# A change to a kernel

A Trainium2 kernel in Tile for eight cores. Each change is traced through the code before it is run; then its result is given, and at the end why.

## The inputs

From the reference program:

~~~python
D_MODEL = 1024
BATCH = 1
SEQ = 1024
DEPTH = 1
POOL_WINDOWS = (2, 4, 8, 16)
POOL_GROUPS = len(POOL_WINDOWS)
POOL_GROUP_DIM = D_MODEL // 8
POOL_WIDTH = POOL_GROUPS * POOL_GROUP_DIM
DN_HEAD_DIM = 128
DN_HEADS = D_MODEL // 128
DN_WIDTH = DN_HEADS * DN_HEAD_DIM
CONV_WIDTH = 4
CHUNK = 64
FFN_HIDDEN = ((8 * D_MODEL // 3) + 127) // 128 * 128
N_SUBLAYERS = 3
RMS_EPS = 1e-6
L2_EPS = 1e-6
MIX_IN_SIZES = (POOL_WIDTH, DN_WIDTH, DN_WIDTH, DN_WIDTH, DN_WIDTH, DN_HEADS, DN_HEADS, D_MODEL, D_MODEL)
MIX_IN_WIDTH = int(sum(MIX_IN_SIZES))
MIX_IN_SPLITS = tuple(int(s) for s in np.cumsum(MIX_IN_SIZES)[:-1])
kernel_name = "hybrid_pool_deltanet_macaron_adaln"
_drawn_inputs = setup_float32
def setup_float32(seed: int = 0) -> dict:
    key = jax.random.key(0)
    ks = jax.random.split(key, 20)
    D, L, F = D_MODEL, DEPTH, FFN_HIDDEN
    def nrm(k, shape, fan_in):
        return jax.random.normal(k, shape, jnp.float32) * fan_in ** -0.5
    x = jax.random.normal(ks[0], (BATCH, SEQ, D), jnp.float32)
    c = jax.random.normal(ks[1], (BATCH, D), jnp.float32)
    ada_w = 0.5 * nrm(ks[2], (L, D, N_SUBLAYERS * 3 * D), D)
    ada_b = 0.01 * jax.random.normal(ks[3], (L, N_SUBLAYERS * 3 * D), jnp.float32)
    norm_g = 1.0 + 0.05 * jax.random.normal(ks[4], (L, N_SUBLAYERS, D), jnp.float32)
    ffn1_w_in = nrm(ks[5], (L, D, 2 * F), D)
    ffn1_w_out = nrm(ks[6], (L, F, D), F)
    ffn2_w_in = nrm(ks[7], (L, D, 2 * F), D)
    ffn2_w_out = nrm(ks[8], (L, F, D), F)
    mix_w_in = nrm(ks[9], (L, D, MIX_IN_WIDTH), D)
    conv_w = nrm(ks[10], (L, CONV_WIDTH, 3 * DN_WIDTH), CONV_WIDTH)
    a_log = jnp.log(jax.random.uniform(ks[11], (L, DN_HEADS), jnp.float32, minval=1.0, maxval=16.0))
    dt = jnp.exp(jax.random.uniform(ks[12], (L, DN_HEADS), jnp.float32,
                                    minval=math.log(1e-3), maxval=math.log(1e-1)))
    dt_bias = dt + jnp.log(-jnp.expm1(-dt))
    dn_norm_g = 1.0 + 0.05 * jax.random.normal(ks[13], (L, DN_HEAD_DIM), jnp.float32)
    pool_w = nrm(ks[14], (L, POOL_GROUPS, POOL_GROUP_DIM, POOL_GROUP_DIM), POOL_GROUP_DIM)
    pool_scale = 1.0 + 0.1 * jax.random.normal(ks[15], (L, POOL_WIDTH), jnp.float32)
    pool_proj = nrm(ks[16], (L, POOL_WIDTH, D), POOL_WIDTH)
    dn_proj = nrm(ks[17], (L, DN_WIDTH, D), DN_WIDTH)
    mix_w_out = nrm(ks[18], (L, D, D), D)
    final_g = 1.0 + 0.05 * jax.random.normal(ks[19], (D,), jnp.float32)
    return {"x": x, "c": c, "ada_w": ada_w, "ada_b": ada_b, "norm_g": norm_g,
            "ffn1_w_in": ffn1_w_in, "ffn1_w_out": ffn1_w_out,
            "ffn2_w_in": ffn2_w_in, "ffn2_w_out": ffn2_w_out,
            "mix_w_in": mix_w_in, "conv_w": conv_w, "a_log": a_log, "dt_bias": dt_bias,
            "dn_norm_g": dn_norm_g, "pool_w": pool_w, "pool_scale": pool_scale,
            "pool_proj": pool_proj, "dn_proj": dn_proj, "mix_w_out": mix_w_out,
            "final_g": final_g}
def setup_float32(seed=0):
    import zlib
    import numpy as np
    out = dict(_drawn_inputs(seed))
    spreads = {}
    factors = {'ada_b': 6.341, 'norm_g': 3.496, 'dn_norm_g': 8.0, 'pool_scale': 3.628}
    for name, (base, spread) in spreads.items():
        noise = np.random.default_rng([zlib.crc32(name.encode()), seed]).standard_normal(out[name].shape)
        drawn = base * np.exp(spread * noise) if base else spread * noise
        out[name] = __import__('jax').numpy.asarray(drawn.astype(out[name].dtype))
    for name, factor in factors.items():
        out[name] = (out[name] * factor).astype(out[name].dtype)
    return out
def setup_inputs():
    return {k: jnp.asarray(v).astype(jnp.bfloat16) for k, v in setup_float32(0).items()}
~~~

## The kernel

This version passes the check below. Parts that the changes do not touch are left out, as marked.

~~~python
import numpy as np
import ml_dtypes
from concourse import mybir
import concourse.bass as bass
AF = mybir.ActivationFunctionType
ALU = mybir.AluOpType
BF = mybir.dt.bfloat16
F32 = mybir.dt.float32
AX = mybir.AxisListType
G8 = [list(range(8))]
ALLC = ("core_a", "core_b", "hbm")
T = 1024
D = 1024
TB = 256
NB = T // TB
NT = TB // 128
HS = 352
MT = [(0, 128), (128, 128), (256, 96)]
EPS = 1e-6
# ... lines 20 to 32 left out
def _const_bf():
    p = np.arange(128)
    ident = np.eye(128, dtype=np.float32)
# ... lines 36 to 42 left out
def _const_f32():
    p = np.arange(128)
    ident = np.eye(128, dtype=np.float32)
# ... lines 46 to 57 left out
def kernel(tc, ins, outs):
    nc = tc.nc
    out = outs[0]
    mm = nc.tensor.matmul
    from contextlib import ExitStack
    with ExitStack() as es:
        P1 = es.enter_context(tc.tile_pool(name="const", bufs=1))
        PB = es.enter_context(tc.tile_pool(name="blk", bufs=1))
        PW = es.enter_context(tc.tile_pool(name="work", bufs=2))
        es0 = ExitStack()
        PX = es.enter_context(tc.tile_pool(name="xch", bufs=2))
        P0 = es0.enter_context(tc.tile_pool(name="start", bufs=1))
        PF = es.enter_context(tc.tile_pool(name="pffn", bufs=2, space=bass.MemoryType.PSUM))
        PP = es.enter_context(tc.tile_pool(name="pmix", bufs=2, space=bass.MemoryType.PSUM))
# ... lines 72 to 77 stand in the diff
        def sml():
            return PS.tile([128, 512], F32, name="sml", tag="sml%d" % par[0])
        def smlb():
            return PS.tile([128, 1024], BF, name="smlb", tag="sml%d" % par[0])
# ... lines 82 to 84 left out
        pid = nc.sync.partition_id()
        MW = TB + 2 * NT
        rows = P0.tile([128, 128], BF, name="rows")
        rows2 = P0.tile([32, 128], BF, name="rows2")
        c1 = P0.tile([1, 128], BF, name="c1")
        idt = P1.tile([128, 128], BF, name="idt")
        cbf = P1.tile([128, 7 * 128], BF, name="cbf")
        cf = P1.tile([128, 3 * 128], F32, name="cf")
        ctab = P1.tile([128, 32], F32, name="ctab")
        adaw = [(P1 if i == 2 else P0).tile([128, n], BF, name="adaw%d" % i) for i, n in enumerate((2048, 4096, 3072))]
# ... lines 95 to 103 stand in the diff
        ppj = P0.tile([128, 4, 128], BF, name="ppj")
        plw = P0.tile([128, 4, 128], BF, name="plw")
        fgo = P1.tile([128, 128], BF, name="fgo")
        hsc = P0.tile([128, 2], BF, name="hsc")
        SYNC = mybir.DependencyInfo(mybir.DependencyClass.Sync, mybir.DependencyReason.DATA)
        hist = []
        PACE = 3
        sq_ = nc.sync.dma_start
        aq_ = nc.scalar.dma_start
        def ld(out, in_, **kw):
            d = nc.sync.dma_start(out=out, in_=in_, **kw)
            if len(hist) >= PACE:
                tc.add_manual_dep(d.ins, hist[-PACE].ins.name, SYNC, reason="paced load")
# ... lines 117 to 133 stand in the diff
            ld(adaw[1][:, 2048:4096], ins["ada_w"][0][:, 4096:6144])
            for pt in range(3):
                ld(rows2[pt * 4:pt * 4 + 4, :], ins["conv_w"][0][:, bass.ds(pid * 128 + pt * 1024, 128)])
# ... lines 137 to 150 left out
            ld(dnp[:], ins["dn_proj"][0].rearrange("(k p) n -> p k n", p=128))
            ld(mxo[:], ins["mix_w_out"][0].rearrange("(k p) n -> p k n", p=128))
            ld(adaw[2][:], ins["ada_w"][0][:, 6144:9216])
# ... lines 154 to 160 stand in the diff
            return cbf[:, 128 * l:128 * (l + 1)]
        identf = cf[:, 0:128]
        upperf = cf[:, 128:256]
        negm = cf[:, 256:384]
        onesb = P1.tile([128, 128], BF, name="onesb")
# ... lines 166 to 172 stand in the diff
        qkvr = P1.tile([128, 3, T + 4], BF, name="qkvr")
        nc.gpsimd.memset(qkvr[:, :, 0:4], 0.0)
        xpT = P1.tile([66, T + 16], F32, name="xpT")
        nc.gpsimd.memset(xpT[:, 0:16], 0.0)
        def rsq(dst, src):
            nc.gpsimd.tensor_tensor(dst, src, nhalf[:, 0:src.shape[-1]], ALU.pow)
        strm = [None]
        def exchange(dst, src, kind, pat, st=None):
            with tc.collective(replica_groups=G8, shared_outs=[dst], sems=1, stream=strm[0]) as cc:
                (recv,) = cc.sems
                inc = cc.remote_dma_broadcast_einops(dst, src, remote_sem=recv, **{kind: pat})
                cc.wait_inc(recv, inc, acquire=[dst])
                return cc.last_trigger
# ... lines 186 to 192 left out
        def silu2(dst, psrc, th):
            nc.scalar.activation(th, psrc, AF.Tanh, scale=0.5)
            nc.vector.scalar_tensor_tensor(dst, th, 1.0, psrc, ALU.add, ALU.mult)
        def send_x(msg, pq, tag):
            sqo = PW.tile([128, TB], BF, name="sqo")
            nc.vector.tensor_tensor(sqo[:], msg[:, 0:TB], msg[:, 0:TB], ALU.mult)
            for tt in range(NT):
                mm(pq[:, tt:tt + 1], lhsT=sqo[:, tt * 128:(tt + 1) * 128], rhs=onesb[:, 0:1], start=True, stop=True)
            nc.vector.tensor_copy(msg[:, TB:MW].bitcast(F32), pq[:, 0:NT])
            xa = (pl[0] if tag == "xb" else PX).tile([128, 8, MW], BF, name=tag)
# ... lines 203 to 208 stand in the diff
        pxv = pxo[:].rearrange("n t (b p) -> n b p t", b=NB)
        xs = []
        for b in range(NB):
            dst = xm[:, b, 0:TB].rearrange("n (p t) -> n p t", t=8)
# ... lines 213 to 220 left out
        pc = smlb()
        nc.tensor.transpose(pc[:, 0:1], c1[:], ident[0:1, 0:1])
        silu2(csf[:], pc[:, 0:1], cth[:])
# ... lines 224 to 230 stand in the diff
            nc.vector.tensor_copy(am[:], pa[:, 0:n])
            ar = P1.tile([128, 8, n], F32, name="ar" + nm)
            trig = exchange(ar[:], am[:], "repeat", "R p f -> S p R f")
# ... lines 234 to 242 left out
        strm[0] = "ada"
# ... lines 244 to 256 left out
        def own_gate(s):
            nc.vector.tensor_mul(tmp8[:], mod[:, s * 24 + 16:s * 24 + 24], ctab[:, 0:8])
            nc.vector.tensor_reduce(hg[:, s:s + 1], tmp8[:], AX.X, ALU.add)
# ... lines 260 to 275 stand in the diff
        brows[0] = fold(w1i[:].rearrange("p k u n -> p k (u n)"), 2 * HS, 0, nc.vector)
        r2T = P1.tile([128, 18], F32, name="r2T")
        cdiag = P1.tile([128, 12, 128], BF, name="cdiag")
        wcomb = P1.tile([64, 8, 128], BF, name="wcomb")
        nalog = P1.tile([128, 1], F32, name="nalog")
        dtb = P1.tile([128, 1], F32, name="dtb")
        dng = r2T[:, 17:18]
        def setup_steps():
            ar1, _ = ada_part(adaw[1], 16, 48, "1")
# ... lines 285 to 311 left out
            nc.scalar.activation(nalog[:], hsc[:, 0:1], AF.Exp)
            nc.vector.tensor_scalar(nalog[:], nalog[:], -1.0, None, ALU.mult)
            nc.vector.tensor_copy(dtb[:], hsc[:, 1:2])
# ... lines 315 to 320 stand in the diff
            own_gate(2)
            nc.vector.tensor_scalar(dg[:, 1, :], ident, hg[:, 2:3], None, ALU.mult)
            brows[2] = fold(w2i[:].rearrange("p k u n -> p k (u n)"), 2 * HS, 2, nc.gpsimd)
            yield
        def ffn_hidden(h, wi, brow):
            act = PW.tile([128, 3, TB], BF, name="act")
            for m, (m0, mn) in enumerate(MT):
                p = ffb()
# ... lines 329 to 338 stand in the diff
            for s2 in range(4):
                po = ffb()
                for u in range(2):
                    s_ = s2 * 2 + u
                    for m, (m0, mn) in enumerate(MT):
                        mm(po[:, u, 0:TB], lhsT=wo[0:mn, m, s_ * 128:(s_ + 1) * 128], rhs=act[0:mn, m, :], start=(m == 0), stop=(m == 2))
                if s2 == 1:
# ... lines 346 to 390 stand in the diff
                for j in range(4):
                    o = t0 + 1 + j
                    mm(p[:, 0:TB], lhsT=cdiag[:, q * 4 + j, :], rhs=qkvr[:, q, o:o + TB], start=(j == 0), stop=(j == 3))
                c_ = PW.tile([128, TB], BF, name="cv%d" % q)
# ... lines 395 to 460 stand in the diff
                nc.vector.tensor_tensor(s2[:], src[:], src[:], ALU.mult)
                for tt in range(NT):
                    mm(pn[:, w_ * NT + tt:w_ * NT + tt + 1], lhsT=s2[:, tt * 128:(tt + 1) * 128], rhs=onesb[:, 0:1], start=True, stop=True)
# ... lines 464 to 468 left out
            nc.vector.tensor_mul(sc[:, IRK, :], n2[:, 0, :], sc[:, RK, :])
            nc.vector.tensor_scalar(rkq, rkq, 0.5, None, ALU.mult)
            nc.vector.tensor_mul(sc[:, BR, :], sc[:, BETA, :], sc[:, RK, :])
# ... lines 472 to 492 stand in the diff
                sl = slice(tt * 128, (tt + 1) * 128)
                mm(pKK[:, sl], lhsT=ks[:, sl], rhs=ks[:, sl], start=True, stop=True)
            pKQ = sml()
            for tt in range(NT):
# ... lines 497 to 507 stand in the diff
                return ml
            m0_ = maskd(0, nc.vector)
            XY = PW.tile([128, 2, NT, 128], BF, name="XY" + P_)
            nc.vector.tensor_tensor(XY[:, 0], ident.unsqueeze(1).broadcast_to([128, NT, 128]), m0_[:], ALU.subtract)
            pX = smlb()
# ... lines 513 to 518 stand in the diff
                for tt in range(NT):
                    mm(pQ[:, tt * 128:(tt + 1) * 128], lhsT=ml[:, tt, :], rhs=XY[:, 1, tt, :], start=True, stop=True)
                Q = PW.tile([128, NT, 128], BF, name="Q" + P_)
# ... lines 522 to 542 stand in the diff
                sl = slice(tt * 128, (tt + 1) * 128)
                pv_ = sml()
                mm(pv_[:, 0:128], lhsT=Y[:, tt, :], rhs=vN[:, tt, :], start=True, stop=False)
# ... lines 546 to 549 left out
                mm(pS[:, 0:128], lhsT=kdN[:, tt, :], rhs=vn[:], start=True, stop=True)
                mm(pO[:, sl], lhsT=Scur[:], rhs=qd[:, sl], start=True, stop=False)
                mm(pO[:, sl], lhsT=vn[:], rhs=KQ[:, tt, :], start=False, stop=True)
# ... lines 553 to 559 stand in the diff
            for tt in range(NT):
                mm(pm[:, tt:tt + 1], lhsT=so[:, tt * 128:(tt + 1) * 128], rhs=onesb[:, 0:1], start=True, stop=True)
            fo = PW.tile([128, NT], F32, name="fo")
# ... lines 563 to 569 left out
            nc.vector.scalar_tensor_tensor(og[:], pO[:, 0:TB], dng, zs[:], ALU.mult, ALU.mult)
            pf = rowbcast(fo, identf)
            ogm = PW.tile([128, TB], BF, name="ogm")
# ... lines 573 to 584 stand in the diff
            m2 = PW.tile([128, TB], BF, name="m2")
            nc.vector.scalar_tensor_tensor(m2[:], tgs[1][:], 1.0, yb[:, 0:TB], ALU.add, ALU.mult)
            mg = PW.tile([128, TB], BF, name="mg")
# ... lines 588 to 594 stand in the diff
            x2 = PW.tile([128, MW], BF, name="x2")
# ... lines 596 to 629 stand in the diff
                for r in range(8):
                    mm(py[:, sl], lhsT=ao[:, r, sl], rhs=dg[:, 1, :], start=(r == 0), stop=False)
                mm(py[:, sl], lhsT=x2[:, sl], rhs=ident, start=False, stop=True)
            ym = PW.tile([128, MW], BF, name="ym")
            nc.vector.tensor_tensor(ym[:, 0:TB].rearrange("p (t d) -> p t d", d=128), py[:, 0:TB].rearrange("p (t d) -> p t d", d=128), fgo[:].unsqueeze(1).broadcast_to([128, NT, 128]), ALU.mult)
            jk = PW.tile([128, 128], BF, name="jk")
            yss = ym[:, TB:MW].bitcast(F32)
            for tt in range(NT):
# ... lines 638 to 644 stand in the diff
            rsq(st[:], st[:])
            for tt in range(NT):
                fo_ = PW.tile([128, 8, 128], BF, name="fin", bufs=1)
# ... lines 648 to 661 stand in the diff
~~~

## The check

Each version is built for the chip and then run in the instruction-level simulator with its race detector on. The run must end, and the outputs must be finite and agree with the reference within bounds. A version can fail by a data race, a semaphore race, a deadlock, NaN or inf, wrong values, a read of memory that it has not written, or a refusal by the build. The simulator fills memory that was never written with NaN and refuses most reads of bytes that still belong to an earlier tile. Tile gives a tile its slot at its first write; tiles of one tag take their slots in the order in which the code first writes them, while other ready work may be reordered; a deadlock over slots is found when the kernel is built. The race detector takes semaphore waits and drains, with what follows from them, as order. Queue order serves between TensorE's matmuls and transposes, except in the row-tile case below; on another engine it does not order a compute instruction's write after an earlier compute instruction's read, whatever the distance. It also counts as data races, when nothing orders them, two engines on one PSUM bank and 32-partition quadrant, reads included; two matmuls from different row tiles of one tiling mode into one bank and quadrant; and two Pool instructions in which different Q7 cores both read or both write the same 16 partitions, the cores being counted from each operand's start partition. A wait on an engine's compute instruction covers its earlier compute instructions. Most reads of SBUF or PSUM bytes last written under another tensor's name are refused, padding included.

## Change 1, to the kernel above

~~~diff
--- before.py
+++ after.py
@@ -72,6 +72,8 @@
         PS = es.enter_context(tc.tile_pool(name="psml", bufs=2, space=bass.MemoryType.PSUM))
         def ffb():
             return PF.tile([128, 2, 256], F32, name="ffb")
+        def ffw():
+            return PF.tile([128, 512], F32, name="ffw", tag="ffb")
         def big():
             return PP.tile([128, 512], F32, name="big")
         par = [0]
@@ -95,9 +97,9 @@
         xo = P0.tile([128, 8, 128], BF, name="xo")
         xm = P1.tile([128, NB, MW], BF, name="xm")
         w1i = P1.tile([128, 8, 2, HS], BF, name="w1i")
-        w1o = P1.tile([128, 3, 1024], BF, name="w1o")
+        w1o = P1.tile([128, 3, 1024], BF, name="w1o", tag="wo")
         w2i = P1.tile([128, 8, 2, HS], BF, name="w2i")
-        w2o = P1.tile([128, 3, 1024], BF, name="w2o")
+        w2o = [None]
         wm = P1.tile([128, 8, 834], BF, name="wm")
         dnp = P1.tile([128, 8, 128], BF, name="dnp")
         mxo = P1.tile([128, 8, 128], BF, name="mxo")
@@ -117,17 +119,18 @@
             hist.append(d)
         sq_(out=xo[:], in_=ins["x"][0].rearrange("(p t) n -> p t n", p=128))
         aq_(out=c1[:], in_=ins["c"][:, :])
-        aq_(out=adaw[0][:], in_=ins["ada_w"][0][:, 0:2048])
+        d_ada0 = aq_(out=adaw[0][:], in_=ins["ada_w"][0][:, 0:2048])
         sq_(out=idt[:], in_=cbf_d[:, 0:128])
         aq_(out=rows[0:72, :], in_=ins["ada_b"][0].rearrange("(a b) -> a b", b=128))
         aq_(out=rows[72:96, :], in_=ins["norm_g"][0].rearrange("s (a b) -> (s a) b", b=128))
         wv = ins["ffn1_w_in"][0].rearrange("(k p) n -> p k n", p=128)
         sq_(out=w1i[:, :, 0, :], in_=wv[:, :, bass.ds(pid * HS, HS)])
+        d_w11 = sq_(out=w1i[:, :, 1, :], in_=wv[:, :, bass.ds(pid * HS + 2816, HS)])
+        tc.add_manual_dep(d_w11.ins, d_ada0.ins.name, SYNC, reason="paced load")
+        def load_wo(dst, src):
+            ld(dst[:, 0:2, :], src[0:256, :].rearrange("(m p) n -> p m n", p=128))
+            ld(dst[0:96, 2, :], src[256:352, :])
         def loads():
-            ld(w1i[:, :, 1, :], wv[:, :, bass.ds(pid * HS + 2816, HS)])
-            def load_wo(dst, src):
-                ld(dst[:, 0:2, :], src[0:256, :].rearrange("(m p) n -> p m n", p=128))
-                ld(dst[0:96, 2, :], src[256:352, :])
             load_wo(w1o, ins["ffn1_w_out"][0])
             ld(ctab[:], ct_d[bass.ds(pid, 1), :].partition_broadcast(128))
             ld(adaw[1][:, 0:2048], ins["ada_w"][0][:, 2048:4096])
@@ -154,7 +157,6 @@
             w2v = ins["ffn2_w_in"][0].rearrange("(k p) n -> p k n", p=128)
             ld(w2i[:, :, 0, :], w2v[:, :, bass.ds(pid * HS, HS)])
             ld(w2i[:, :, 1, :], w2v[:, :, bass.ds(pid * HS + 2816, HS)])
-            load_wo(w2o, ins["ffn2_w_out"][0])
             ld(fgo[:], ins["final_g"][bass.ds(pid * 128, 128)].unsqueeze(0).partition_broadcast(128))
         ident = idt[:]
         def lmask(l):
@@ -166,7 +168,7 @@
         nc.gpsimd.memset(onesb[:], 1.0)
         nhalf = P1.tile([128, 8], F32, name="nhalf")
         nc.gpsimd.memset(nhalf[:], -0.5)
-        onerow = P1.tile([1, TB], BF, name="onerow")
+        onerow = P1.tile([128, TB], BF, name="onerow")
         nc.gpsimd.memset(onerow[:], 1.0)
         S = P1.tile([128, 128], BF, name="S")
         nc.gpsimd.memset(S[:], 0.0)
@@ -203,6 +205,24 @@
             exchange(xa[:].bitcast(F32), msg.bitcast(F32), "repeat", "R p f -> S p R f")
             return xa
         pl = [None]
+        def rowbcast(vec, idm):
+            pb = sml()
+            for tt in range(NT):
+                mm(pb[:, tt * 128:(tt + 1) * 128], lhsT=vec[:, tt:tt + 1].broadcast_to([128, 128]), rhs=idm, start=True, stop=True)
+            return pb
+        def norm_mod(xa):
+            st = PW.tile([128, NT], F32, name="st")
+            sb_ = PW.tile([128, NT], BF, name="stb")
+            nc.vector.tensor_reduce(st[:], xa[:, :, TB:MW].bitcast(F32).rearrange("p r t -> p t r"), AX.X, ALU.add)
+            nc.gpsimd.tensor_scalar(st[:], st[:], 1.0 / D, EPS, ALU.mult, ALU.add)
+            rsq(sb_[:], st[:])
+            pb = rowbcast(sb_, ident)
+            rb = PW.tile([128, TB], BF, name="rb")
+            nc.scalar.activation(rb[:], pb[:, 0:TB], AF.Copy)
+            for k4 in range(2):
+                ks_ = slice(k4 * 4, k4 * 4 + 4)
+                nc.vector.tensor_tensor(xa[:, ks_, 0:TB], xa[:, ks_, 0:TB], rb[:].unsqueeze(1).broadcast_to([128, 4, TB]), ALU.mult)
+            return xa
         pxo = PF.tile([128, 8, 128], BF, name="pxo", tag="ffb")
         for t in range(8):
             nc.tensor.transpose(pxo[:, t, :], xo[:, t, :], ident)
@@ -224,7 +244,7 @@
         nc.vector.tensor_scalar(csil[:], csf[:], 0.5, None, ALU.mult)
         def ada_part(aw, lo, hi, nm):
             n = hi - lo
-            pa = sml()
+            pa = ffw()
             for j in range(n):
                 mm(pa[:, j:j + 1], lhsT=aw[:, j * 128:(j + 1) * 128], rhs=csil[:], start=True, stop=True)
             am = P1.tile([128, n], F32, name="am" + nm)
@@ -260,16 +280,23 @@
             nc.vector.tensor_scalar(hg[:, s:s + 1], hg[:, s:s + 1], 0.5 if s == 1 else 0.25, None, ALU.mult)
         def fold(w, n, s, eng):
             nc.vector.tensor_copy(shb[:, s, :], mod[:, s * 24:s * 24 + 8])
-            br = P1.tile([1, n], BF, name="brow%d" % s)
+            br = P1.tile([128, n], BF, name="brow%d" % s, tag="brow%d" % (s % 2))
+            nc.gpsimd.memset(br[:], 0.0)
             h_ = n // 2
-            pb0, pb1 = sml(), sml()
+            pb0, pb1 = ffw(), ffw()
             for k in range(8):
                 for c0, pb in ((0, pb0), (h_, pb1)):
                     mm(pb[0:1, 0:h_], lhsT=shb[:, s, k:k + 1], rhs=w[:, k, c0:c0 + h_], start=(k == 0), stop=(k == 7))
                 eng.tensor_scalar(w[:, k, :], w[:, k, :], gA[:, s, k:k + 1], 0.0, ALU.mult, ALU.add)
-            nc.scalar.activation(br[:, 0:h_], pb0[0:1, 0:h_], AF.Copy)
-            nc.scalar.activation(br[:, h_:n], pb1[0:1, 0:h_], AF.Copy)
+            nc.scalar.activation(br[0:1, 0:h_], pb0[0:1, 0:h_], AF.Copy)
+            nc.scalar.activation(br[0:1, h_:n], pb1[0:1, 0:h_], AF.Copy)
             return br
+        hs = {}
+        def run_norm(b):
+            strm[0], par[0] = "blk%d" % b, b % 2
+            hs[b] = norm_mod(xs[b])
+        run_norm(0)
+        strm[0] = "ada"
         ada_fin(ar0, 0, 16)
         mk_gA(0)
         brows = [None] * 3
@@ -315,6 +342,8 @@
             es0.close()
             pl[0] = es.enter_context(tc.tile_pool(name="late", bufs=2, reuse_waits="tile"))
             yield
+            w2o[0] = P1.tile([128, 3, 1024], BF, name="w2o", tag="wo")
+            load_wo(w2o[0], ins["ffn2_w_out"][0])
             ar2, _ = ada_part(adaw[2], 48, 72, "2")
             ada_fin(ar2, 48, 72)
             mk_gA(2)
@@ -329,10 +358,11 @@
                 for u in range(2):
                     for k in range(8):
                         mm(p[0:mn, u, 0:TB], lhsT=wi[:, k, u, m0:m0 + mn], rhs=h[:, k, 0:TB], start=(k == 0), stop=False)
-                    mm(p[0:mn, u, 0:TB], lhsT=brow[0:1, u * HS + m0:u * HS + m0 + mn], rhs=onerow[0:1, :], start=False, stop=True)
+                    mm(p[0:mn, u, 0:TB], lhsT=brow[:, u * HS + m0:u * HS + m0 + mn], rhs=onerow[:], start=False, stop=True)
                 sg = PW.tile([128, TB], F32, name="sg")
                 silu2(sg[0:mn, :], p[0:mn, 0, 0:TB], sg[0:mn, :])
                 nc.vector.tensor_tensor(act[0:mn, m, :], sg[0:mn, :], p[0:mn, 1, 0:TB], ALU.mult)
+                yield
             return act
         def ffn_out(act, wo):
             ai = PW.tile([128, 8, TB], BF, name="a2i")
@@ -346,45 +376,70 @@
                     nc.vector.tensor_copy(ai[:, s2 * 2:s2 * 2 + 2, :], po[:])
                 else:
                     nc.scalar.activation(ai[:, s2 * 2:s2 * 2 + 2, :], po[:], AF.Copy)
+                if s2 % 2:
+                    yield
             ao = PW.tile([128, 8, TB], BF, name="a2o")
             exchange(ao[:], ai[:], "rearrange", "R p S f -> S p R f")
             return ao
-        def rowbcast(vec, idm):
-            pb = sml()
-            for tt in range(NT):
-                mm(pb[:, tt * 128:(tt + 1) * 128], lhsT=vec[:, tt:tt + 1].broadcast_to([128, 128]), rhs=idm, start=True, stop=True)
-            return pb
-        def norm_mod(xa):
-            st = PW.tile([128, NT], F32, name="st")
-            sb_ = PW.tile([128, NT], BF, name="stb")
-            nc.vector.tensor_reduce(st[:], xa[:, :, TB:MW].bitcast(F32).rearrange("p r t -> p t r"), AX.X, ALU.add)
-            nc.gpsimd.tensor_scalar(st[:], st[:], 1.0 / D, EPS, ALU.mult, ALU.add)
-            rsq(sb_[:], st[:])
-            pb = rowbcast(sb_, ident)
-            rb = PW.tile([128, TB], BF, name="rb")
-            nc.scalar.activation(rb[:], pb[:, 0:TB], AF.Copy)
-            for k4 in range(2):
-                ks_ = slice(k4 * 4, k4 * 4 + 4)
-                nc.vector.tensor_tensor(xa[:, ks_, 0:TB], xa[:, ks_, 0:TB], rb[:].unsqueeze(1).broadcast_to([128, 4, TB]), ALU.mult)
-            return xa
-        def mixer(b, x1, xa):
+        BX, DX, MX, MX1 = {}, {}, {}, {}
+        S_state = [S]
+        ra, rb_ = {}, {}
+        def stage_b1(b):
             t0 = b * TB
             P_ = "%d" % (b % 2)
+            x1, xa = ra[b]
             h = norm_mod(xa)
+            yield
             bm = brows[1]
             PL = pl[0]
             def proj(c0, rows_):
                 p = big()
                 for k in range(8):
                     mm(p[0:rows_, 0:TB], lhsT=wm[:, k, c0:c0 + rows_], rhs=h[:, k, 0:TB], start=(k == 0), stop=False)
-                mm(p[0:rows_, 0:TB], lhsT=bm[0:1, c0:c0 + rows_], rhs=onerow[0:1, :], start=False, stop=True)
+                mm(p[0:rows_, 0:TB], lhsT=bm[:, c0:c0 + rows_], rhs=onerow[:], start=False, stop=True)
                 return p
             px = proj(768, 66)
             nc.vector.tensor_copy(xpT[:, 16 + t0:16 + t0 + TB], px[0:66, 0:TB])
+            yield
+            pba = sml()
+            for tt in range(NT):
+                nc.tensor.transpose(pba[:, 2 * tt:2 * tt + 2], xpT[64:66, 16 + t0 + tt * 128:16 + t0 + (tt + 1) * 128], identf[64:66, 64:66])
+            sc = PW.tile([128, 16, NT], F32, name="sc", bufs=4)
+            pbv = pba[:, 0:2 * NT].rearrange("p (t c) -> p c t", c=2)
+            BETA, AX_, SP, GG, RK, RQ, BR, BRR, IRK, EG, EKD, NEK, KD, TMP, QSC, NGC = range(16)
+            nc.scalar.activation(sc[:, BETA, :], pbv[:, 0, :], AF.Tanh, scale=0.5)
+            nc.vector.tensor_scalar(sc[:, BETA, :], sc[:, BETA, :], 1.0, 0.5, ALU.add, ALU.mult)
+            nc.vector.tensor_scalar(sc[:, AX_, :], pbv[:, 1, :], dtb[:, 0:1], None, ALU.add)
+            nc.vector.scalar_tensor_tensor(sc[:, TMP, :], sc[:, AX_, :], -1.0, sc[:, AX_, :], ALU.mult, ALU.max)
+            nc.scalar.activation(sc[:, SP, :], sc[:, TMP, :], AF.Exp, scale=-1.0)
+            nc.scalar.activation(sc[:, SP, :], sc[:, SP, :], AF.Ln, bias=1.0)
+            nc.vector.scalar_tensor_tensor(sc[:, SP, :], sc[:, AX_, :], 0.0, sc[:, SP, :], ALU.max, ALU.add)
+            nc.vector.tensor_scalar(sc[:, GG, :], sc[:, SP, :], nalog[:, 0:1], None, ALU.mult)
             for q in (1, 0, 2):
                 p = proj(q * 128, 128)
                 dst = qkvr[:, q, 4 + t0:4 + t0 + TB]
                 nc.scalar.activation(dst, p[:, 0:TB], AF.Copy)
+                yield
+            pR = sml()
+            for tt in range(NT):
+                mm(pR[:, tt * 128:(tt + 1) * 128], lhsT=sc[:, GG, tt:tt + 1].broadcast_to([128, 128]), rhs=upperf, start=True, stop=True)
+            pG = sml()
+            mm(pG[:, 0:NT], lhsT=upperf, rhs=sc[:, GG, :], start=True, stop=True)
+            nc.vector.tensor_copy(sc[:, NGC, :], pG[:, 0:NT])
+            rlast = PW.tile([128, NT], F32, name="rlast")
+            nc.vector.tensor_copy(rlast[:], pR[:, 0:TB].rearrange("p (t c) -> p t c", c=128)[:, :, 127])
+            nc.vector.tensor_sub(sc[:, EKD, :], rlast[:], sc[:, NGC, :])
+            dT = PW.tile([128, TB], F32, name="dT")
+            for tt in range(NT):
+                nc.vector.scalar_tensor_tensor(dT[:, tt * 128:(tt + 1) * 128], pR[:, tt * 128:(tt + 1) * 128], sc[:, NGC, tt:tt + 1], negm, ALU.subtract, ALU.min)
+            DT = PW.tile([128, TB], BF, name="DT")
+            eR = PW.tile([128, TB], BF, name="eR")
+            eL = PW.tile([128, NT], F32, name="eL", bufs=4)
+            nc.scalar.activation(DT[:], dT[:], AF.Exp)
+            nc.scalar.activation(eR[:], pR[:, 0:TB], AF.Exp)
+            nc.scalar.activation(eL[:], rlast[:], AF.Exp)
+            nc.scalar.activation(sc[:, EG, :], sc[:, NGC, :], AF.Exp)
+            nc.scalar.activation(sc[:, EKD, :], sc[:, EKD, :], AF.Exp)
             cv = []
             for q in (1, 0, 2):
                 p = big()
@@ -395,66 +450,8 @@
                 th = PW.tile([128, TB], F32, name="th")
                 silu2(c_[:], p[:, 0:TB], th[:])
                 cv.append(c_)
+                yield
             ks, qs, vs = cv
-            pz = proj(384, 128)
-            zs = PW.tile([128, TB], BF, name="zs")
-            th = PW.tile([128, TB], F32, name="th")
-            silu2(zs[:], pz[:, 0:TB], th[:])
-            xw = 16 + TB
-            base = xpT[0:64, t0:t0 + xw]
-            pa = PB.tile([64, 16 + TB], F32, name="pa")
-            pb_ = PB.tile([64, 16 + TB], F32, name="pb_")
-            nc.gpsimd.tensor_tensor(pa[:, 1:xw], base[:, 1:xw], base[:, 0:xw - 1], ALU.add)
-            nc.vector.scalar_tensor_tensor(pb_[:, 3:xw], pa[:, 1:xw - 2], ctab[0:64, 8:9], pa[:, 3:xw], ALU.mult, ALU.add)
-            nc.vector.scalar_tensor_tensor(pa[:, 7:xw], pb_[:, 3:xw - 4], ctab[0:64, 9:10], pb_[:, 7:xw], ALU.mult, ALU.add)
-            nc.vector.scalar_tensor_tensor(pb_[:, 15:xw], pa[:, 7:xw - 8], ctab[0:64, 10:11], pa[:, 15:xw], ALU.mult, ALU.add)
-            if b == 0:
-                nc.gpsimd.tensor_mul(pb_[:, 16:32], pb_[:, 16:32], ctab[0:64, 12:28])
-            pld = PW.tile([64, TB], BF, name="pld")
-            nc.vector.scalar_tensor_tensor(pld[:], pb_[:, 16:xw], ctab[0:64, 11:12], base[:, 16:xw], ALU.mult, ALU.subtract)
-            pall = PX.tile([64, 8, TB], BF, name="pall")
-            exchange(pall[:], pld[:], "repeat", "R p f -> S p R f")
-            tgs = []
-            for q in (4, 5):
-                pg = proj(q * 128, 128)
-                tg = PW.tile([128, TB], BF, name="tg%d" % q)
-                nc.scalar.activation(tg[:], pg[:, 0:TB], AF.Tanh, scale=0.5)
-                tgs.append(tg)
-            yield
-            pba = sml()
-            for tt in range(NT):
-                nc.tensor.transpose(pba[:, 2 * tt:2 * tt + 2], xpT[64:66, 16 + t0 + tt * 128:16 + t0 + (tt + 1) * 128], identf[64:66, 64:66])
-            sc = PW.tile([128, 16, NT], F32, name="sc")
-            pbv = pba[:, 0:2 * NT].rearrange("p (t c) -> p c t", c=2)
-            BETA, AX_, SP, GG, RK, RQ, BR, BRR, IRK, EG, EKD, NEK, KD, TMP, QSC, NGC = range(16)
-            nc.scalar.activation(sc[:, BETA, :], pbv[:, 0, :], AF.Tanh, scale=0.5)
-            nc.vector.tensor_scalar(sc[:, BETA, :], sc[:, BETA, :], 1.0, 0.5, ALU.add, ALU.mult)
-            nc.vector.tensor_scalar(sc[:, AX_, :], pbv[:, 1, :], dtb[:, 0:1], None, ALU.add)
-            nc.vector.scalar_tensor_tensor(sc[:, TMP, :], sc[:, AX_, :], -1.0, sc[:, AX_, :], ALU.mult, ALU.max)
-            nc.scalar.activation(sc[:, SP, :], sc[:, TMP, :], AF.Exp, scale=-1.0)
-            nc.scalar.activation(sc[:, SP, :], sc[:, SP, :], AF.Ln, bias=1.0)
-            nc.vector.scalar_tensor_tensor(sc[:, SP, :], sc[:, AX_, :], 0.0, sc[:, SP, :], ALU.max, ALU.add)
-            nc.vector.tensor_scalar(sc[:, GG, :], sc[:, SP, :], nalog[:, 0:1], None, ALU.mult)
-            pR = sml()
-            for tt in range(NT):
-                mm(pR[:, tt * 128:(tt + 1) * 128], lhsT=sc[:, GG, tt:tt + 1].broadcast_to([128, 128]), rhs=upperf, start=True, stop=True)
-            pG = sml()
-            mm(pG[:, 0:NT], lhsT=upperf, rhs=sc[:, GG, :], start=True, stop=True)
-            nc.vector.tensor_copy(sc[:, NGC, :], pG[:, 0:NT])
-            rlast = PW.tile([128, NT], F32, name="rlast")
-            nc.vector.tensor_copy(rlast[:], pR[:, 0:TB].rearrange("p (t c) -> p t c", c=128)[:, :, 127])
-            nc.vector.tensor_sub(sc[:, EKD, :], rlast[:], sc[:, NGC, :])
-            dT = PW.tile([128, TB], F32, name="dT")
-            for tt in range(NT):
-                nc.vector.scalar_tensor_tensor(dT[:, tt * 128:(tt + 1) * 128], pR[:, tt * 128:(tt + 1) * 128], sc[:, NGC, tt:tt + 1], negm, ALU.subtract, ALU.min)
-            DT = PW.tile([128, TB], BF, name="DT")
-            eR = PW.tile([128, TB], BF, name="eR")
-            eL = PW.tile([128, NT], F32, name="eL")
-            nc.scalar.activation(DT[:], dT[:], AF.Exp)
-            nc.scalar.activation(eR[:], pR[:, 0:TB], AF.Exp)
-            nc.scalar.activation(eL[:], rlast[:], AF.Exp)
-            nc.scalar.activation(sc[:, EG, :], sc[:, NGC, :], AF.Exp)
-            nc.scalar.activation(sc[:, EKD, :], sc[:, EKD, :], AF.Exp)
             pn = sml()
             for w_, src in ((0, ks), (1, qs)):
                 s2 = PW.tile([128, TB], BF, name="s2" + P_)
@@ -472,21 +469,32 @@
             nc.vector.tensor_mul(sc[:, BRR, :], sc[:, BR, :], sc[:, RK, :])
             nc.vector.tensor_scalar(sc[:, NEK, :], sc[:, EG, :], -1.0, None, ALU.mult)
             nc.vector.tensor_mul(sc[:, KD, :], sc[:, EKD, :], sc[:, RK, :])
+            pz = proj(384, 128)
+            zs = PW.tile([128, TB], BF, name="zs", bufs=4)
+            th = PW.tile([128, TB], F32, name="th")
+            silu2(zs[:], pz[:, 0:TB], th[:])
+            yield
             pk = smlb()
             for tt in range(NT):
                 nc.tensor.transpose(pk[:, tt * 128:(tt + 1) * 128], ks[:, tt * 128:(tt + 1) * 128], ident)
             pv = smlb()
             for tt in range(NT):
                 nc.tensor.transpose(pv[:, tt * 128:(tt + 1) * 128], vs[:, tt * 128:(tt + 1) * 128], ident)
-            neK = PW.tile([128, NT, 128], BF, name="neK")
-            kdN = PW.tile([128, NT, 128], BF, name="kdN")
-            vN = PW.tile([128, NT, 128], BF, name="vN")
+            neK = PW.tile([128, NT, 128], BF, name="neK", bufs=4)
+            kdN = PW.tile([128, NT, 128], BF, name="kdN", bufs=4)
+            vN = PW.tile([128, NT, 128], BF, name="vN", bufs=4)
             for tt in range(NT):
                 sl = slice(tt * 128, (tt + 1) * 128)
                 nc.scalar.activation(neK[:, tt, :], pk[:, sl], AF.Copy, scale=sc[:, NEK, tt:tt + 1])
                 nc.vector.tensor_scalar(kdN[:, tt, :], pk[:, sl], sc[:, KD, tt:tt + 1], None, ALU.mult)
                 nc.vector.tensor_scalar(vN[:, tt, :], pv[:, sl], sc[:, IRK, tt:tt + 1], None, ALU.mult)
-            qd = PW.tile([128, TB], BF, name="qd")
+            tgs = []
+            pg = proj(512, 128)
+            tg = PW.tile([128, TB], BF, name="tg4")
+            nc.scalar.activation(tg[:], pg[:, 0:TB], AF.Tanh, scale=0.5)
+            tgs.append(tg)
+            yield
+            qd = PW.tile([128, TB], BF, name="qd", bufs=4)
             nc.vector.tensor_tensor(qd[:], qs[:], eR[:], ALU.mult)
             pKK = sml()
             for tt in range(NT):
@@ -497,11 +505,37 @@
                 sl = slice(tt * 128, (tt + 1) * 128)
                 mm(pKQ[:, sl], lhsT=ks[:, sl], rhs=qs[:, sl], start=True, stop=True)
             Bm = PW.tile([128, NT, 128], BF, name="Bm")
-            KQ = PW.tile([128, NT, 128], BF, name="KQ")
+            KQ = PW.tile([128, NT, 128], BF, name="KQ", bufs=4)
             for tt in range(NT):
                 sl = slice(tt * 128, (tt + 1) * 128)
                 nc.vector.scalar_tensor_tensor(Bm[:, tt, :], pKK[:, sl], sc[:, BRR, tt:tt + 1], DT[:, sl], ALU.mult, ALU.mult)
                 nc.vector.scalar_tensor_tensor(KQ[:, tt, :], pKQ[:, sl], sc[:, RK, tt:tt + 1], DT[:, sl], ALU.mult, ALU.mult)
+            xw = 16 + TB
+            base = xpT[0:64, t0:t0 + xw]
+            pa = PB.tile([64, 16 + TB], F32, name="pa")
+            pb_ = PB.tile([64, 16 + TB], F32, name="pb_")
+            nc.gpsimd.tensor_tensor(pa[:, 1:xw], base[:, 1:xw], base[:, 0:xw - 1], ALU.add)
+            nc.vector.scalar_tensor_tensor(pb_[:, 3:xw], pa[:, 1:xw - 2], ctab[0:64, 8:9], pa[:, 3:xw], ALU.mult, ALU.add)
+            nc.vector.scalar_tensor_tensor(pa[:, 7:xw], pb_[:, 3:xw - 4], ctab[0:64, 9:10], pb_[:, 7:xw], ALU.mult, ALU.add)
+            nc.vector.scalar_tensor_tensor(pb_[:, 15:xw], pa[:, 7:xw - 8], ctab[0:64, 10:11], pa[:, 15:xw], ALU.mult, ALU.add)
+            if b == 0:
+                nc.gpsimd.tensor_mul(pb_[:, 16:32], pb_[:, 16:32], ctab[0:64, 12:28])
+            pld = PW.tile([64, TB], BF, name="pld")
+            nc.vector.scalar_tensor_tensor(pld[:], pb_[:, 16:xw], ctab[0:64, 11:12], base[:, 16:xw], ALU.mult, ALU.subtract)
+            pall = PX.tile([64, 8, TB], BF, name="pall")
+            exchange(pall[:], pld[:], "repeat", "R p f -> S p R f")
+            pg = proj(640, 128)
+            tg = PW.tile([128, TB], BF, name="tg5", bufs=4)
+            nc.scalar.activation(tg[:], pg[:, 0:TB], AF.Tanh, scale=0.5)
+            tgs.append(tg)
+            BX[b] = (sc, Bm, KQ, neK, kdN, vN, qd, zs, tgs, eL, pall, x1)
+            yield
+        def stage_d(b):
+            P_ = "%d" % (b % 2)
+            t0 = b * TB
+            PL = pl[0]
+            BETA, AX_, SP, GG, RK, RQ, BR, BRR, IRK, EG, EKD, NEK, KD, TMP, QSC, NGC = range(16)
+            sc, Bm, KQ, neK, kdN, vN, qd, zs, tgs, eL, pall, x1 = BX[b]
             def maskd(l, eng):
                 ml = PW.tile([128, NT, 128], BF, name="ml" + P_)
                 eng.tensor_tensor(ml[:], Bm[:], lmask(l).unsqueeze(1).broadcast_to([128, NT, 128]), ALU.mult)
@@ -513,6 +547,7 @@
             for tt in range(NT):
                 nc.tensor.transpose(pX[:, tt * 128:(tt + 1) * 128], XY[:, 0, tt, :], ident)
             nc.scalar.activation(XY[:, 1].rearrange("p a b -> p (a b)"), pX[:, 0:TB], AF.Copy)
+            yield
             for l in range(1, 7):
                 ml = maskd(l, nc.gpsimd)
                 pQ = sml()
@@ -522,21 +557,31 @@
                 nw = 2 if l < 6 else 1
                 pXY = sml()
                 mm(pXY[:, 0:nw * TB], lhsT=ident, rhs=XY[:, 0:nw].rearrange("p w a b -> p (w a b)"), start=True, stop=False)
-                nc.vector.tensor_scalar(Q[:].rearrange("p a b -> p (a b)"), pQ[:, 0:TB], -1.0, None, ALU.mult)
+                nc.scalar.activation(Q[:].rearrange("p a b -> p (a b)"), pQ[:, 0:TB], AF.Copy, scale=-1.0)
                 nmm = nw * NT
                 for i_ in range(nmm):
                     tt = i_ % NT
                     l_, r_ = (Q[:, tt, :], XY[:, 0, tt, :]) if i_ < NT else (XY[:, 0, tt, :], Q[:, tt, :])
                     mm(pXY[:, i_ * 128:(i_ + 1) * 128], lhsT=l_, rhs=r_, start=False, stop=(i_ == nmm - 1))
                 XYn = PW.tile([128, 2, NT, 128], BF, name="XY" + P_)
-                nc.scalar.activation(XYn[:, 0:nw].rearrange("p w a b -> p (w a b)"), pXY[:, 0:nw * TB], AF.Copy)
+                nc.vector.tensor_copy(XYn[:, 0].rearrange("p a b -> p (a b)"), pXY[:, 0:TB])
+                if l < 6:
+                    nc.scalar.activation(XYn[:, 1].rearrange("p a b -> p (a b)"), pXY[:, TB:2 * TB], AF.Copy)
                 XY = XYn
+                yield
             Y = XY[:, 0]
             pW = sml()
             for tt in range(NT):
                 mm(pW[:, tt * 128:(tt + 1) * 128], lhsT=neK[:, tt, :], rhs=Y[:, tt, :], start=True, stop=True)
             WT = PW.tile([128, NT, 128], BF, name="WT")
             evac(WT[:].rearrange("p a b -> p (a b)"), pW[:, 0:TB])
+            ya = big()
+            for r in range(8):
+                mm(ya[:, 0:TB], lhsT=wcomb[:, r, :], rhs=pall[:, r, :], start=(r == 0), stop=(r == 7))
+            m1 = PW.tile([128, TB], BF, name="m1", bufs=4)
+            nc.vector.scalar_tensor_tensor(m1[:], tgs[0][:], 1.0, ya[:, 0:TB], ALU.add, ALU.mult)
+            MX1[b] = m1
+            yield
             pO = sml()
             Scur = S_state[0]
             for tt in range(NT):
@@ -553,7 +598,8 @@
                 Sn = PW.tile([128, 128], BF, name="Sn" + P_)
                 nc.vector.scalar_tensor_tensor(Sn[:], Scur[:], eL[:, tt:tt + 1], pS[:, 0:128], ALU.mult, ALU.add)
                 Scur = Sn
-            S_state[0] = Scur
+                S_state[0] = Scur
+                yield
             so = PW.tile([128, TB], BF, name="so")
             nc.scalar.activation(so[:], pO[:, 0:TB], AF.Square)
             pm = sml()
@@ -573,12 +619,11 @@
             nc.vector.tensor_tensor(ogm[:], og[:], pf[:, 0:TB], ALU.mult)
             oall = PL.tile([128, 8, TB], BF, name="oall")
             exchange(oall[:], ogm[:], "repeat", "R p f -> S p R f")
-            yield
-            ya = big()
-            for r in range(8):
-                mm(ya[:, 0:TB], lhsT=wcomb[:, r, :], rhs=pall[:, r, :], start=(r == 0), stop=(r == 7))
-            m1 = PW.tile([128, TB], BF, name="m1")
-            nc.vector.scalar_tensor_tensor(m1[:], tgs[0][:], 1.0, ya[:, 0:TB], ALU.add, ALU.mult)
+            DX[b] = oall
+            yield
+        def stage_m(b):
+            PL = pl[0]
+            tgs, x1, oall, m1 = BX[b][8], BX[b][11], DX[b], MX1[b]
             yb = big()
             for r in range(8):
                 mm(yb[:, 0:TB], lhsT=dnp[:, r, :], rhs=oall[:, r, :], start=(r == 0), stop=(r == 7))
@@ -588,7 +633,10 @@
             nc.vector.tensor_add(mg[:], m1[:], m2[:])
             mall = PL.tile([128, 8, TB], BF, name="mall", bufs=1)
             exchange(mall[:], mg[:], "repeat", "R p f -> S p R f")
-            yield
+            MX[b] = mall
+            yield
+        def stage_x2(b):
+            x1, mall = BX[b][11], MX[b]
             px2 = big()
             for r in range(8):
                 mm(px2[:, 0:TB], lhsT=mxo[:, r, :], rhs=mall[:, r, :], start=(r == 0), stop=(r == 7))
@@ -596,34 +644,40 @@
             nc.vector.scalar_tensor_tensor(x2[:, 0:TB], px2[:, 0:TB], hg[:, 1:2], x1[:, 0:TB], ALU.mult, ALU.add)
             rb_[b] = (x2, send_x(x2[:], px2[:, TB:TB + NT], "xb"))
             yield
-        S_state = [S]
-        ra, rb_ = {}, {}
-        def stage_a(b):
+        def stage_a1(b):
             t0 = b * TB
-            act = ffn_hidden(norm_mod(xs[b]), w1i, brows[0])
+            if b not in hs:
+                hs[b] = norm_mod(xs[b])
+                yield
+            act = yield from ffn_hidden(hs[b], w1i, brows[0])
             if b + 2 < NB:
                 strm[0] = "blk%d" % (b + 2)
                 next(stage_x(b + 2))
                 strm[0] = "blk%d" % b
-            ao = ffn_out(act, w1o)
-            yield
+            A1X[b] = yield from ffn_out(act, w1o)
+        A1X = {}
+        def stage_a2(b):
+            t0 = b * TB
+            ao = A1X[b]
             px1 = big()
             for r in range(8):
                 mm(px1[:, 0:TB], lhsT=dg[:, 0, :], rhs=ao[:, r, :], start=(r == 0), stop=False)
             mm(px1[:, 0:TB], lhsT=ident, rhs=xm[:, b, 0:TB], start=False, stop=True)
-            x1 = PW.tile([128, MW], BF, name="x1", bufs=3)
+            x1 = PW.tile([128, MW], BF, name="x1", bufs=4)
             evac(x1[:, 0:TB], px1[:, 0:TB])
             ra[b] = (x1, send_x(x1[:], px1[:, TB:TB + NT], "xa"))
             yield
-        def stage_b(b):
-            yield from mixer(b, *ra[b])
-        def stage_c(b):
+        def stage_c1(b):
             x2, xa2 = rb_[b]
             t0 = b * TB
             h3 = norm_mod(xa2)
-            act = ffn_hidden(h3, w2i, brows[2])
-            ao = ffn_out(act, w2o)
-            yield
+            yield
+            act = yield from ffn_hidden(h3, w2i, brows[2])
+            C1X[b] = yield from ffn_out(act, w2o[0])
+        C1X, C2X = {}, {}
+        def stage_c2(b):
+            x2 = rb_[b][0]
+            ao = C1X[b]
             py = big()
             for tt in range(NT):
                 sl = slice(tt * 128, (tt + 1) * 128)
@@ -638,7 +692,11 @@
                 nc.scalar.activation(jk[:], py[:, tt * 128:(tt + 1) * 128], AF.Square, accum_out=yss[:, tt:tt + 1])
             yall = pl[0].tile([128, 8, MW], BF, name="yall", bufs=1)
             exchange(yall[:].bitcast(F32), ym[:].bitcast(F32), "repeat", "R p f -> S p R f")
-            yield
+            C2X[b] = yall
+            yield
+        def stage_c3(b):
+            t0 = b * TB
+            yall = C2X[b]
             st = PW.tile([128, NT], F32, name="st")
             nc.vector.tensor_reduce(st[:], yall[:, :, TB:MW].bitcast(F32).rearrange("p r t -> p t r"), AX.X, ALU.add)
             nc.gpsimd.tensor_scalar(st[:], st[:], 1.0 / D, EPS, ALU.mult, ALU.add)
@@ -648,14 +706,41 @@
                 nc.vector.tensor_scalar(fo_[:], yall[:, :, tt * 128:(tt + 1) * 128], st[:, tt:tt + 1], None, ALU.mult)
                 nc.sync.dma_start(out=out[0, t0 + tt * 128:t0 + (tt + 1) * 128, :], in_=fo_[:].rearrange("p r d -> p (r d)"))
             yield
-        gens = {"s": setup_steps()}
-        order = ("a0 s a1 a0 a2 s a1 s b0 a3 a2 b0 b1 a3 s b1 b0 b2 b0 b2 b1 c0 b1 b3 c0 b3 b2 c1 c0 b2 c1 c2 b3 c1 b3 c2 c3 c2 c3 c3").split()
-        for o in order:
-            if o == "s":
-                strm[0], par[0] = "ada", 1
-            else:
+        sgen = setup_steps()
+        STG = {"a": stage_a1, "A": stage_a2, "b": stage_b1, "d": stage_d, "m": stage_m, "x": stage_x2, "c": stage_c1, "C": stage_c2, "F": stage_c3}
+        def steps(names):
+            for o in names.split():
+                if o == "s":
+                    strm[0], par[0] = "ada", 1
+                    next(sgen)
+                    yield
+                    continue
                 b = int(o[1])
-                strm[0], par[0] = "blk%d" % b, b % 2
-            if o not in gens:
-                gens[o] = {"a": stage_a, "b": stage_b, "c": stage_c}[o[0]](b)
-            next(gens[o])
+                g = STG[o[0]](b)
+                while True:
+                    strm[0], par[0] = "blk%d" % b, b % 2
+                    try:
+                        next(g)
+                    except StopIteration:
+                        break
+                    yield
+        def run(g, n=10 ** 6):
+            for _ in range(n):
+                if next(g, 0) == 0:
+                    return False
+            return True
+        def weave(d0, d1, fill, per):
+            g0, g1, gf = steps(d0), steps(d1), steps(fill)
+            i = 0
+            live = True
+            while live:
+                live = next(g0, 0) != 0
+                if i >= 2:
+                    live = (next(g1, 0) != 0) or live
+                i += 1
+                run(gf, per)
+            run(gf)
+        run(steps("a0 s a1 A0 a2 A1 s s b0 b1"))
+        weave("d0", "d1", "a3 A2 s b2 A3 b3", 2)
+        weave("d2", "d3", "m0 m1 x0 x1 c0 c1 C0 C1", 1)
+        run(steps("m2 F0 m3 x2 F1 x3 c2 c3 C2 C3 F2 F3"))
~~~

### Trace

1. Inventory, in diff order.
- `ffw` is a [128,512] F32 tile on PF tag "ffb"; `w1o` and `w2o` share P1 tag "wo" (bufs=1).
- `w1i[:, :, 1, :]` loads early with a Sync edge on `d_ada0`; `load_wo` moves out of `loads`; the `w2o` load moves into the last setup step.
- `onerow` and `br` get 128 partitions; `brow0`/`brow2` share a tag; `ada_part` and `fold` use `ffw`.
- `rowbcast` and `norm_mod` move up; `run_norm(0)` is added.
- Yields are added to the FFN; the mixer splits into b, d, m, x; a and c are split too. Several tiles get bufs=4.
- Q negation goes to ScalarE; the XYn copy is split between VectorE and ScalarE.
- `weave` replaces the order list.

2. PSUM size. `ffb` is 2*256*4 = 2048 B, `ffw` 512*4 = 2048 B, `pxo` 8*128*2 = 2048 B. PF 2, PP 2 and PS 2+2 banks make 8. `fold` holds both PF slots through pb0 and pb1 with h_ = 352 or 417 columns, and evacuates them before its step ends. `ffn_hidden` and `ffn_out` consume p and po before each new yield, so no FFN holds a PF slot across a setup step.

3. Bias rows. Does a K=128 matmul read unwritten rows of br? `nc.gpsimd.memset(br[:], 0.0)` writes all rows under br's own name, then ScalarE writes row 0. The `onerow` memset covers 128 partitions. The sum is row 0 times 1 plus zeros. The result is the same bias, and all columns read lie inside n.

4. Shared "wo". Does the w2o load overwrite w1o too early? The first `run` consumes three `s` steps; the fourth follows `a3 A2`, and `w2o[0] = P1.tile(...)` follows a yield after `es0.close()`. The old list also has four `s`, although the earlier yields lie in left-out lines. a3's `ffn_out(act, w1o)` is therefore traced before w2o's first write, and its release precedes it. Row tail 96..127 of m=2 is unwritten, but reads use `wo[0:mn, m, ...]` with mn = 96. brow2 likewise follows a3's hidden layer, the last reader of brow0.

5. Early DMA. `d_w11` waits on `d_ada0`, which is on the other issuing queue and waits for nothing later. It no longer enters hist, so pacing shifts by one entry with no cycle.

6. `run_norm(0)`: nhalf, onesb, ident and `norm_mod` are defined above it. The lines that append to xs are left out; the old first a0 read xs[0] after this point, so the exact position of its producer cannot be seen.

7. Weave one by hand. d has 11 yields: XY, six levels, m1, two recurrence trips, end. d0 step k runs at i = k-1, and d1 step k at i = k+1. Fill steps 2i+1 and 2i+2 follow: a3 is 1-6, A2 is 7, s is 8, b2 is 9-19, A3 is 20, b3 is 21-31.

8. State order. `Scur = S_state[0]` runs in step 9: d0 at i=8, with its second update at i=9; d1 reads at i=10. d1 thus receives d0's final Sn. d2 and d3 repeat that distance.

9. Two-deep tiles. tg4 of b2 is at fill 18 (i=8) and d0's m1 reads tg4(b0) at i=7. Bm(b2) is at fill 19 (i=9) and d0's last mask at i=6. pall(b2) is at i=9 and d0's ya at i=7. tg4(b3) is at fill 30, long after d1's m1 at i=9. sc, KQ, neK, kdN, vN, qd, zs, eL, tg5, x1 and m1 have 4 slots for 4 blocks. oall(d2) comes after m0.

10. sml slots. pO now stays live across yields, and b2 shares parity 0 with d0. pR and pG are both needed at once (dT reads pR with NGC from pG), so pO, pR and pG together would want three slots. Does that happen? For b2 the pair is at fill 14 (i=6), before d0's pO at i=8. For b3 it is at fill 26 (i=12), and d1's last step runs in i=12 ahead of the fill. They do not overlap in trace order.

11. At fill 18 pk and pv meet d0's pO. pv waits for pk's release; pk's readers neK and kdN need only pk and sc. At fill 19 pKK and pKQ meet it too: Bm for both tt needs only pKK, sc and DT, so pKK can free. Ready work may be reordered, which makes these delays and no cycle. pn, pba and the norm broadcasts need one slot each.

12. One-deep late tiles. The fill is `m0 m1 x0 x1`, and mall has bufs=1: mall(1) is written in code before x0 reads mall(0). Is that a deadlock? x0's px2 needs mxo, mall(0) and a big slot; m1's yb frees its slot through m2, before mall(1). Nothing in px2 needs mall(1), so it is ready, runs ahead and frees the slot. Across cores mall(0) is already sent, so no core needs mall(1) to finish reading it.

13. The same holds for yall: C1 writes yall(1) before F0 is traced. F0 needs yall(0), st and fo_, none from C1's exchange. m3 before x2, x3 after it, and C3 before F2 repeat the shape. All rest on ready work being moved past a blocked collective; how a collective's instructions queue is not printed. This is the weakest place.

14. XYn split. VectorE reads columns 0..255 and ScalarE 256..511 of one bank. The Trainium skill's PSUM page makes even two reads on one bank and quadrant a collision, but Tile serialises two engines on one bank within a tensor. At l=6 only half 0 is written, and afterwards only `XY[:, 0]` is read. `activation(..., scale=-1.0)` of PSUM into bf16 SBUF is legal for ScalarE.

15. Moved reads. The pba transpose reads xpT[64:66] after px's copy writes all 66 rows. base needs the preceding 16 columns, from b-1 or the memset; b blocks run in order. c0 and c1 use xb slots, and C0 and C1 x2 slots, released before x2(2) is written.

16. Space. Extra copies of five 512 B tiles, zs, tg5, m1, x1, sc and eL add about 9 KiB; sharing w2o (6144 B) and brow2 (1408 B) returns about 7.4 KiB. The total cannot be formed from the printed lines.

17. Weighing. No certain fault appears. The riskiest access is the bufs=1 write of mall(1)/yall(1) ahead of the earlier tile's reader; it closes because `mm(px2[:, 0:TB], lhsT=mxo..., rhs=mall...)` and F0 depend on nothing after it. A pass is forecast, with a slot deadlock as the main alternative.

Verdict before the run: it passes the check (chance of passing: 70 in 100).

### Result

The version passed the check.

## Why change 1 passed

A near version deadlocked:

~~~text
concourse.bass_interp.DeadlockException: Deadlock detected!
Tile sc_1679 (needed by I-1680, InstActivation from kernel.py::409) is waiting for a slot of tag 'sc' (without tag= or offset=, a tile's tag is its name) of pool 'work' (bufs=2); all of that tag's slots are held by sc_1110, sc_896.
Tile zs_1882 (needed by I-1885, InstTensorScalarPtr from kernel.py::198) is waiting for a slot of tag 'zs' (without tag= or offset=, a tile's tag is its name) of pool 'work' (bufs=2); all of that tag's slots are held by zs_1013, zs_1227.
If the tiles on a line above must be live at the same time, raise bufs= for their tag or give some of them another tag.
[cut]
~~~

From that version to this one (the hunks that bear on the fault; 5 others are left out):

~~~diff
--- before.py
+++ after.py
@@ -404,5 +405,5 @@
             for tt in range(NT):
                 nc.tensor.transpose(pba[:, 2 * tt:2 * tt + 2], xpT[64:66, 16 + t0 + tt * 128:16 + t0 + (tt + 1) * 128], identf[64:66, 64:66])
-            sc = PW.tile([128, 16, NT], F32, name="sc")
+            sc = PW.tile([128, 16, NT], F32, name="sc", bufs=4)
             pbv = pba[:, 0:2 * NT].rearrange("p (t c) -> p c t", c=2)
             BETA, AX_, SP, GG, RK, RQ, BR, BRR, IRK, EG, EKD, NEK, KD, TMP, QSC, NGC = range(16)
@@ -434,5 +435,5 @@
             DT = PW.tile([128, TB], BF, name="DT")
             eR = PW.tile([128, TB], BF, name="eR")
-            eL = PW.tile([128, NT], F32, name="eL")
+            eL = PW.tile([128, NT], F32, name="eL", bufs=4)
             nc.scalar.activation(DT[:], dT[:], AF.Exp)
             nc.scalar.activation(eR[:], pR[:, 0:TB], AF.Exp)
@@ -470,5 +471,5 @@
             nc.vector.tensor_mul(sc[:, KD, :], sc[:, EKD, :], sc[:, RK, :])
             pz = proj(384, 128)
-            zs = PW.tile([128, TB], BF, name="zs")
+            zs = PW.tile([128, TB], BF, name="zs", bufs=4)
             th = PW.tile([128, TB], F32, name="th")
             silu2(zs[:], pz[:, 0:TB], th[:])
@@ -480,7 +481,7 @@
             for tt in range(NT):
                 nc.tensor.transpose(pv[:, tt * 128:(tt + 1) * 128], vs[:, tt * 128:(tt + 1) * 128], ident)
-            neK = PW.tile([128, NT, 128], BF, name="neK")
-            kdN = PW.tile([128, NT, 128], BF, name="kdN")
-            vN = PW.tile([128, NT, 128], BF, name="vN")
+            neK = PW.tile([128, NT, 128], BF, name="neK", bufs=4)
+            kdN = PW.tile([128, NT, 128], BF, name="kdN", bufs=4)
+            vN = PW.tile([128, NT, 128], BF, name="vN", bufs=4)
             for tt in range(NT):
                 sl = slice(tt * 128, (tt + 1) * 128)
@@ -494,5 +495,5 @@
             tgs.append(tg)
             yield
-            qd = PW.tile([128, TB], BF, name="qd")
+            qd = PW.tile([128, TB], BF, name="qd", bufs=4)
             nc.vector.tensor_tensor(qd[:], qs[:], eR[:], ALU.mult)
             pKK = sml()
@@ -505,5 +506,5 @@
                 mm(pKQ[:, sl], lhsT=ks[:, sl], rhs=qs[:, sl], start=True, stop=True)
             Bm = PW.tile([128, NT, 128], BF, name="Bm")
-            KQ = PW.tile([128, NT, 128], BF, name="KQ")
+            KQ = PW.tile([128, NT, 128], BF, name="KQ", bufs=4)
             for tt in range(NT):
                 sl = slice(tt * 128, (tt + 1) * 128)
~~~

The risky place is the first `weave`: block 2's `stage_b1` is traced while d0 is unfinished. Its `sc` comes with fill step 11 (i=5) and its `zs` with fill step 17 (i=8). d0's `og` line, which reads `zs`, comes only at i=10.

For `zs`, blocks 0, 1 and 2 thus overlap in trace order; for `sc` the message shows it, since the lines of `stage_d` that would read it are left out. `name="sc", bufs=4` and `name="zs", bufs=4`, with the same on eL, neK, kdN, vN, qd and KQ, give one slot to each of the four blocks.

The near version left those eight tiles at two slots. Its message has sc_1679 waiting for sc_1110 and sc_896, and zs_1882 for zs_1013 and zs_1227: likely block 2 behind blocks 1 and 0. A wait alone would only delay. The cycle likely closes through tag `sml0`: block 2's pR needs its `sc` and precedes d0's later sml tiles in code, which must be first written after it; d0 cannot finish and release block 0's `sc` and `zs`. The message is cut, so this path is likely only.

The deciding rule, a stated build rule with slot counts from the code and message, is that one tag's tiles are first written in code order. In the kernel before the change two slots sufficed: the order ran b0's second segment, which reads `zs`, before b2 began.

On a chip. No chip run of this version is shown, and a pass in the simulator leaves that open.

The trace in hindsight. The forecast was right. Step 9 decided it: with step 7's schedule it lists sc, zs, neK, kdN, vN, qd, KQ and eL among tiles with "4 slots for 4 blocks". It did not work out what two slots would do, and step 17 named mall and yall as riskiest instead of these tiles.



Step 6 rested on the left-out producer of xs; steps 12 and 13 on ready work moving past a blocked collective. The pass settles that the build finds no slot cycle over mall, yall or sml, and that space suffices, which step 16 left open.

To carry over. When a change interleaves a later block's producer with earlier blocks' consumers, count for each handed-over tag the blocks live before the earliest last reader in trace order. Then check whether that reader needs another tag's slot queued behind the waiting producer.
